# A change to a kernel

A Trainium2 kernel in raw Bass. Each change is traced through the code before it is run; then its result is given, and at the end why.

## The inputs

From the reference program:

~~~python
D_MODEL = 1024
BATCH = 1
SEQ = 1024
DEPTH = 1
CHUNK = 64
D_MIX = D_MODEL
RET_WIDTH = D_MIX // 2
RET_HEADS = 4
RET_DK = RET_WIDTH // RET_HEADS
RET_DV = RET_WIDTH // RET_HEADS
ROPE_BASE = 10000.0
GLA_WIDTH = D_MIX - RET_WIDTH
GLA_HEADS = 4
GLA_KEY_WIDTH = GLA_WIDTH // 2
GLA_DK = GLA_KEY_WIDTH // GLA_HEADS
GLA_DV = GLA_WIDTH // GLA_HEADS
GLA_GATE_RANK = 16
GLA_GATE_TAU = 16.0
D_FF = 4 * D_MODEL
LN_EPS = 1e-5
DEEPNORM_ALPHA = (2.0 * DEPTH) ** 0.25
DEEPNORM_BETA = (8.0 * DEPTH) ** -0.25
IN_SPLITS = (RET_WIDTH, RET_WIDTH, RET_WIDTH, RET_WIDTH,
             GLA_KEY_WIDTH, GLA_KEY_WIDTH, GLA_WIDTH, GLA_WIDTH, GLA_GATE_RANK)
D_IN_PROJ = sum(IN_SPLITS)
VALUE_SLOTS = (2, 6)
_first_inputs = first_inputs
_narrow_inputs = first_inputs
MEM_LEN = 256
D_MIX_2 = D_MODEL
SSD_WIDTH = D_MIX_2 // 2
SSD_HEAD_DIM = 64
SSD_HEADS = SSD_WIDTH // SSD_HEAD_DIM
SSD_GROUPS = 2
SSD_HEADS_PER_GROUP = SSD_HEADS // SSD_GROUPS
SSD_STATE = 128
SSD_CONV = 4
def setup_inputs(seed=0):
    out = dict(first_inputs(seed))
    for name, value in second_inputs(seed + 1).items():
        if name != "x":
            out[name + "_2"] = value
    return out
def setup_inputs(seed=0):
    import zlib
    import numpy as np
    out = dict(_drawn_inputs(seed))
    spreads = {}
    factors = {}
    for name, (base, spread) in spreads.items():
        noise = np.random.default_rng([zlib.crc32(name.encode()), seed]).standard_normal(out[name].shape)
        drawn = base * np.exp(spread * noise) if base else spread * noise
        out[name] = jnp.asarray(drawn.astype(out[name].dtype))
    for name, factor in factors.items():
        out[name] = (out[name] * factor).astype(out[name].dtype)
    return out
~~~

## The kernel

This version passes the check below. Parts that the changes do not touch are left out, as marked.

~~~python
from contextlib import ExitStack
import numpy as np
import concourse.bass as bass
from concourse import mybir
P = 128
SEQ = 1024
D = 1024
TT = SEQ // P
KT = D // P
HALF = 512
CHUNK = 64
EPS = 1e-5
# ... lines 13 to 17 left out
O_SCALE = 8.0
# ... lines 19 to 21 left out
F16 = mybir.dt.float16
# ... lines 23 to 45 left out
MIX2.update(dt=[(1536, 8)], s5rg=[(1544, 512)], rgg=[(2056, 256)])
def chunk_places(chunks):
    places, at = {}, 0
# ... lines 49 to 87 left out
def program(nc, I, out, block_decay):
    ctx = ExitStack()
    with ctx:
# ... lines 91 to 94 left out
        R = sb("R", [P, TT, D])
        XT = sb("XT", [P, 2, KT, SEQ], F16)
        Hf = sb("Hf", [P, 8192])
        H = Hf[:, :].bitcast(F16).rearrange("p (l k n) -> p l k n", l=2, k=KT)
        WS = sb("WS", [P, 2, 2048])
        WB = sb("WB", [P, 2, 2, 4096], F16)
        S = sb("S", [P, 15, 1024])
# ... lines 102 to 107 left out
        SM = sb("SM", [P, 88])
        PS = ctx.enter_context(nc.psum_tensor("PS", [P, 8, 512], F32))
        IDENT, LE, GT, ONES = (BASE[:, i, :] for i in range(4))
        TMP = S[:, 13:15, :].rearrange("p a n -> p (a n)").rearrange("p (q n) -> p q n", n=HALF)
# ... lines 112 to 123 left out
        corner_sum, corner_hi, corner_sums = sem("corner_sum"), sem("corner_hi"), sem("corner_sums")
        job_done = sem("job_done")
        side_done = sem("side_done")
        evac = [sem(f"evac{b}") for b in range(8)]
        tmp_full = sem("tmp_full")
        piece_done = sem("piece_done")
# ... lines 130 to 144 left out
        par_in = {n: sem(f"par_{n}") for n in ("ret", "gla", "ln1", "ln2", "rg", "s5", "iota", "ln1_2", "ln2_2", "ln3_2")}
# ... lines 146 to 155 left out
        NF = 4096 // HALF
        FAST = {"mlp1": range(2, NF), "mlp2": range(2, NF)}
# ... lines 158 to 180 left out
        def up_chunk(m, u):
            return C[m] + (2 * u - 1 if u else 0)
# ... lines 183 to 197 left out
        def form_at(m, u, form, l):
            i, a = FORM_INDEX[form], fast_slot(m, u)
            slot, i = (a, i) if i < 4 else (1 - a, i - 4)
            return WB[:, slot, l, i * 1024:(i + 1) * 1024].rearrange("p (k n) -> p k n", k=4)
        PRODUCTS = (("q21", "a12", 0), ("q11", "a11", 2), ("t1", "s1", 0), ("t2", "s2", 2), ("q22", "s4", 0),
                    ("t3", "s3", 2), ("t4", "a22", 2))
# ... lines 204 to 218 stand in the diff
        RU["mask"] = lambda h: S[:, 11, h * P:(h + 1) * P]
        RU["qdec"] = lambda h: S[:, 11, (4 + h) * P:(5 + h) * P]
        GU = {n: unit(S, i) for n, i in dict(q=0, k=1, b=2, bm=3, glr=8, kn=10).items()}
        GU.update({n: unit(R, i) for n, i in dict(eb=0, ebl=1, p1=2, p2=3, e1=4, e2=5).items()})
        GU.update(v=unit(S, 4, 2), gg=unit(R, 6, 2), on=unit(R, 4, 2), gw=S[:, 11, 512:768],
                  masks=S[:, 11, 0:512].rearrange("p (a n) -> p a n", a=4),
                  a=unit(S, 0, 4).rearrange("p (h t f n) -> p h t f n", h=2, t=TT, f=2),
                  st=unit(S, 6, 2).rearrange("p (c n) -> p c n", n=P))
# ... lines 227 to 289 left out
        VE = [Hf[:, 2048:3072], Hf[:, 6144:7168]]
# ... lines 291 to 352 left out
        res_ready = sem("res_ready")
# ... lines 354 to 393 left out
        def _(sp):
# ... lines 395 to 413 left out
            def wide_chunk(c, pieces):
                width = sum(n for _, _, n in pieces)
                for hf in range(2):
                    dst = WS[:, hf, 0:4 * width].rearrange("p (k n) -> p k n", k=4)
# ... lines 418 to 473 left out
        loaded_at = []
# ... lines 475 to 477 left out
        def _(pool):
# ... lines 479 to 489 left out
            def split_down(m, u, gated=False):
                c, slot = down_chunk(m, u), down_slot(m, u)
                if gated:
                    gate_rows(c)
                for hf in range(2):
                    pool.wait_ge(w_hi, hi_count(c) + 1 + hf)
                    n = slice(hf * 2048, (hf + 1) * 2048)
                    pool.tensor_tensor(WB[:, slot, 1, n], WS[:, hf, :], WB[:, slot, 0, n],
                                       ALU.subtract).then_inc(w_stage_free, 1)
# ... lines 499 to 509 left out
            def gate_columns(c, n):
                need_wide(pool, LATE_JOBS[n])
                row = S[:, 9, n * HALF:(n + 1) * HALF].rearrange("p (a n) -> p a n", a=1).to_broadcast([P, 4, HALF])
                for hf in range(2):
                    pool.wait_ge(w_loaded[hf], loaded_at[c])
# ... lines 515 to 517 left out
            def gate_rows(c):
                for hf in range(2):
                    row = S[:, 12, hf * HALF:(hf + 1) * HALF].rearrange("p (a n) -> p a n", a=1).to_broadcast(
                        [P, 4, HALF])
                    pool.wait_ge(w_loaded[hf], loaded_at[c])
# ... lines 523 to 525 left out
            def split_narrow(c, width):
                n = 4 * width
                for hf in range(2):
                    pool.wait_ge(w_hi, hi_count(c) + 1 + hf)
                    hi, lo = (rank_pair(hf, 0), rank_pair(hf, 1)) if c == C["glr"] else (
                        WB[:, c % 2, l, hf * n:(hf + 1) * n] for l in range(2))
                    pool.tensor_tensor(lo, WS[:, hf, 0:n], hi, ALU.subtract).then_inc(w_stage_free, 1)
# ... lines 533 to 544 left out
            def residual(tail, first, rows_at):
                pool.wait_ge(ln_rows, tail + 1)
                need_side_done(pool, SIDE[first] + 15)
                pool.wait_ge(piece_done, PIECES[first])
                for t in range(TT):
                    pool.tensor_tensor(R[:, t, :], R[:, t, :], S[:, rows_at, :], ALU.mult)
                    pool.drain()
                    pool.tensor_tensor(R[:, t, :], R[:, t, :], S[:, rows_at + 1, :], ALU.add)
                    pool.drain().then_inc(res_ready, 1)
            c = 0
            while c < N_CHUNKS:
                if c in (C["mlp1"], C["mlp2"]):
# ... lines 557 to 565 stand in the diff
                        if u in FAST[m]:
                            split_forms(m, u)
                        elif u > 1:
                            split(up_chunk(m, u) % 2, hi_count(up_chunk(m, u)) + 1)
                        split_down(m, u - 1, m == "mlp1")
                    split_down(m, NF - 1, m == "mlp1")
# ... lines 572 to 587 left out
            for t in range(TT - 1):
                pool.wait_ge(rows_ready, 8 * 6 + t + 1)
                pool.tensor_tensor(R[:, t, :], R[:, t, :], S[:, 1, :], ALU.add)
                pool.drain().then_inc(res_ready, 1)
        used_jobs = []
# ... lines 593 to 595 left out
        def _(pe):
# ... lines 597 to 622 left out
            def early_rows(c, A, t, ready=None):
                if t == 0:
                    pe.wait_ge(w_split, c + 1)
                    pe.wait_ge(piece_done, ready)
# ... lines 627 to 691 left out
            W = WB[:, C["glr"] % 2, 0, 0:256]
# ... lines 693 to 714 left out
            RU = ret_units
            def gate_job(pr, j):
                W = wide(C[f"gg{pr}"], 256)
# ... lines 718 to 724 left out
            for h in range(-1, 4):
                if h < 3:
                    pe.wait_ge(w_split, C[f"ret{h + 1}"] + 1)
                    W = wide(C[f"ret{h + 1}"])
# ... lines 729 to 799 left out
            GU = gla_units
# ... lines 801 to 803 left out
            for pr in range(2):
                pe.wait_ge(w_split, C[f"gla{pr}"] + 1)
                W = wide(C[f"gla{pr}"])
# ... lines 807 to 902 left out
            def out_projection(c0, A, src, ks=range(KT), started=False):
                for n, t in OUT_ORDER:
# ... lines 905 to 908 left out
                    W = wide(c0 + n)
# ... lines 910 to 1022 left out
            W = wide(C["z"])
# ... lines 1024 to 1044 left out
            def key_job(i):
# ... lines 1046 to 1050 left out
                W = wide(C[f"wk{n}"])
# ... lines 1052 to 1060 left out
            def value_job(i):
# ... lines 1062 to 1064 left out
                W = wide(C[f"wv{n}"])
# ... lines 1066 to 1072 left out
            for g in range(2):
                pe.wait_ge(w_split, C[f"ssd{g}"] + 1)
                W = wide(C[f"ssd{g}"])
# ... lines 1076 to 1141 left out
            W = wide(C["s5rg"])
# ... lines 1143 to 1156 left out
            W = wide(C["rgg"], 256)
# ... lines 1158 to 1193 left out
            for jj in range(8):
                tile = slice(jj * P, (jj + 1) * P)
                first, last = jj % 4 == 0, jj % 4 == 3
# ... lines 1197 to 1319 left out
        def _(act):
            J = [0]
            K = [0]
            Q = [0]
# ... lines 1324 to 1334 left out
            def to_tmp(src, func, scale=1.0, bias=0.0, extra=0):
                q = Q[0]
                Q[0] += 1
                if q >= 4:
                    act.wait_ge(piece_done, q - 3 + extra)
                return act.activation(TMP[:, q % 4, :], src, func, scale=scale, bias=bias)
# ... lines 1341 to 1349 left out
            def normalise(dst, t):
                NT[0] += 1
                act.wait_ge(norm_ready, NT[0])
                act.activation(dst, R[:, t, :], ACT.Identity, scale=SD[:, 2, t:t + 1],
                               bias=SM[:, 40 + t:41 + t]).then_inc(rows_ready, 1)
# ... lines 1355 to 1357 left out
            def round_half(slot, hf, n, loaded, used):
                if used is not None:
                    act.wait_ge(job_done, used)
                act.wait_ge(w_loaded[hf], loaded)
                act.activation(rank_pair(hf, 0) if n == 64 else WB[:, slot, 0, hf * n:(hf + 1) * n], WS[:, hf, 0:n],
                               ACT.Copy, scale=W_SCALE)
                act.activation(WS[:, hf, 0:n], WS[:, hf, 0:n], ACT.Copy, scale=W_SCALE).then_inc(w_hi, 1)
            def round_part(c, hf):
                round_half(c % 2, hf, 4 * narrow.get(c, HALF), loaded_at[c], used_jobs[c - 2] if c > 1 else None)
            def round_chunk(c):
                for hf in range(2):
                    if c in (C["out0"], C["out1"]):
                        act.wait_ge(w_gated, 2 * (c - C["out0"]) + hf + 1)
                    round_part(c, hf)
# ... lines 1372 to 1405 left out
            RU = ret_units
# ... lines 1407 to 1415 left out
            for h in range(-1, 4):
                nxt = h < 3
                if nxt:
                    if h >= 0:
                        act.wait_ge(mix_v, mv_ret(h, "rot"))
                    for j in range(4):
# ... lines 1422 to 1432 left out
                        dst, turned = (RU["qr"], RU["sw"]) if j < 2 else (RU["kr"], RU["swk"])
# ... lines 1434 to 1472 left out
            def queries_keys():
                for j in range(4):
                    b = wide_in()
                    dst = GU["q"] if j < 2 else GU["k"]
                    act.activation(dst[:, (j % 2) * HALF:(j % 2 + 1) * HALF], PS[:, b, :], ACT.Copy,
                                   scale=(0.125 if j < 2 else 1.0) * UNSCALE).then_inc(evac[b], 1)
            GU = gla_units
# ... lines 1480 to 1485 left out
            def load_x(hf):
                t = slice(4 * hf, 4 * hf + 4)
                act.dma_start(R[:, t, :], I["x"][0].rearrange("(t p) f -> p t f", p=P)[:, t, :]).then_inc(x_in[hf], 16)
            GU = gla_units
            v3 = GU["v"].rearrange("p (t n) -> p t n", t=TT)
            for pr in range(2):
# ... lines 1492 to 1496 left out
                for hf in range(2):
                    b = side_in()
                    z = GU["e1"][:, hf * HALF:(hf + 1) * HALF]
                    act.activation(z, PS[:, b, :], ACT.Identity, bias=col("gate_b", pr)).then_inc(evac[b], 1)
# ... lines 1501 to 1505 left out
                act.activation(GU["e2"], GU["e2"], ACT.Ln, bias=1.0).then_inc(mix_a, 1)
# ... lines 1507 to 1509 left out
                def values(j):
                    b = wide_in()
                    act.activation(v3[:, 2 * j:2 * j + 2, :], PS[:, b, :].rearrange("p (t n) -> p t n", t=2),
                                   ACT.Copy, scale=UNSCALE).then_inc(evac[b], 1)
# ... lines 1514 to 1526 left out
                for g in range(2):
                    b = side_in()
                    act.activation(GU["kn"][:, g * HALF:(g + 1) * HALF], PS[:, b, :],
                                   ACT.Copy).then_inc(evac[b], 1)
                round_chunk(C[("gla1", "out1")[pr]])
# ... lines 1532 to 1536 left out
                K[0] = k0 + 20
                for hh in range(2):
                    for hf in range(2):
# ... lines 1540 to 1553 stand in the diff
                    for _ in range(roots):
                        root_at(t)
                    normalise(S[:, 2 + t % 4, :] if roots == 2 else R[:, t, :], t)
# ... lines 1557 to 1564 stand in the diff
            load_x(1)
# ... lines 1566 to 1584 stand in the diff
                            setup(i)
                        act.wait_ge(job_done, j + 1)
                        q = Q[0]
# ... lines 1588 to 1600 stand in the diff
                    elif u == NF - 1 and u in fast:
                        act.wait_ge(up_done, 14 * (FAST_BASE[m] + u - 1))
                    else:
                        act.wait_ge(job_done, used_jobs[down_chunk(m, u) - 2])
                def round_down(u, hf):
                    c = down_chunk(m, u)
                    if m == "mlp1":
                        act.wait_ge(w_gated, 5 + 2 * u + hf)
                    down_free(u, hf)
                    round_half(down_slot(m, u), hf, 2048, loaded_at[c], None)
                def form_round(u, form):
                    return act.activation(form_at(m, u, form, 0), quad_stage(form), ACT.Copy)
                def up_forms(u):
                    c, at = up_chunk(m, u), FAST_BASE[m] + u - 2
                    if u == fast[0]:
                        act.wait_ge(job_done, used_jobs[up_chunk(m, u - 1)])
                    else:
                        act.wait_ge(up_done, 14 * at)
                    for hf, forms in enumerate((("q11",), ("q21", "q22"))):
                        act.wait_ge(w_loaded[hf], loaded_at[c])
                        for form in forms:
                            act.activation(form_at(m, u, form, 0), quad_stage(form), ACT.Copy, scale=W_SCALE)
                        act.drain()
# ... lines 1624 to 1632 stand in the diff
                    act.wait_ge(form_sum, 4 * at + 3)
                    form_round(u, "t3").then_inc(form_hi, 1)
                def last_form(u):
# ... lines 1636 to 1639 left out
                def fast_hidden(u):
                    at = FAST_BASE[m] + u - 2
                    def keep(i, job, f):
                        act.wait_ge(up_done, 14 * at + job + 1)
                        bank = 4 + (2 if job in (6, 7) else 0) + f
                        act.activation(kept(m, i, f), PS[:, bank, :], ACT.Copy).then_inc(up_kept, 1)
                    def squared(n):
# ... lines 1647 to 1651 left out
                        act.activation(TMP[:, q % 4, :], TMP[:, q % 4, :], ACT.Square).then_inc(tmp_full, 1)
# ... lines 1653 to 1666 left out
                    for f in range(2):
                        act.wait_ge(up_done, 14 * at + 13 + f)
                        q = Q[0]
                        to_tmp(PS[:, 6 + f, :], ACT.Relu, scale=UNSCALE * F_SCALE ** 0.5).then_inc(up_last, 1)
                        act.drain()
                        act.activation(TMP[:, q % 4, :], TMP[:, q % 4, :], ACT.Square).then_inc(tmp_full, 1)
# ... lines 1673 to 1693 left out
                def s5_setup(i):
                    if i == 1:
                        act.wait_ge(s5_free, 1)
                        s5_load(0)
                        act.activation(q(0), col("log_step", 0, 8), ACT.Exp).then_inc(s5_a, 1)
                    if i == 4:
                        act.wait_ge(s5_p, 1)
                        act.activation(q(3), q(1), ACT.Exp)
                        act.activation(q(4), q(1), ACT.Tanh, scale=0.5)
                        act.activation(q(6), q(2), ACT.Abs)
                        act.activation(q(5), q(2), ACT.Sin, scale=TWO_PI)
                        act.activation(q(7), q(2), ACT.Sin, scale=TWO_PI / 2)
                        act.drain()
                        act.activation(q(6), q(6), ACT.Sin, scale=-TWO_PI, bias=HALF_PI).then_inc(s5_a, 1)
                    if i == 7:
# ... lines 1709 to 1720 stand in the diff
                        last_form(u)
                        fast_hidden(u)
# ... lines 1723 to 1733 stand in the diff
                J[0] += 16
                if not last:
                    s5_turn(7)
                if last:
                    act.wait_ge(res_ready, 24)
                load_rows(name, lnw, lnb, 0 if last else 8)
                if last:
# ... lines 1741 to 1761 left out
            for q in range(4):
                b = side_in()
                to_tmp(PS[:, b, :], ACT.Copy, X_SCALE).then_inc(tmp_full, 1)
            act.activation(AROW, col("a_log", 0, 8), ACT.Exp)
            J[0] = ssd_wide(0, 0)
            for g in range(2):
                for f in range(4):
# ... lines 1769 to 1771 left out
                    for hf in range(2):
                        b = wide_in()
                        act.activation(RAW[n % 2][:, hf * HALF:(hf + 1) * HALF], PS[:, b, :],
                                       ACT.Copy, scale=UNSCALE).then_inc(evac[b], 1)
# ... lines 1776 to 1805 left out
                for t in range(TT):
# ... lines 1807 to 1811 left out
                    for i in {3 - g: [0], 4: [1], 6: [2], 7: [3]}.get(t, ()):
                        b = wide_in()
                        dst = (VE[i % 2][:, (i // 2) * HALF:(i // 2 + 1) * HALF] if g else
# ... lines 1815 to 1863 left out
            for i in range(2):
                for f in range(2):
                    for hf in range(2):
                        b = side_in()
                        act.activation(S[:, (2, 8)[i] + f, hf * HALF:(hf + 1) * HALF], PS[:, b, :], ACT.Sigmoid,
                                       bias=col(("rg_ba", "rg_bx")[i], f)).then_inc(evac[b], 1)
# ... lines 1870 to 1917 left out
            for f in range(2):
                for hf in range(2):
                    b = side_in()
                    act.activation(S[:, 10 + f, hf * HALF:(hf + 1) * HALF], PS[:, b, :], ACT.Sigmoid,
                                   bias=col("s5_glu_b", f)).then_inc(evac[b], 1)
# ... lines 1923 to 1938 left out
            for n in range(2):
                for hh in range(2):
                    h = 2 * n + hh
                    def head_turn(q):
                        K[0] = att_side(h, "t", q)
                        b = side_in()
                        act.activation(PTC[:, :, 2 * q * P:(2 * q + 2) * P],
                                       PS[:, b, :].rearrange("p (m n) -> p m n", m=2), ACT.Copy).then_inc(evac[b], 1)
                    for q in range(4):
# ... lines 1948 to 1967 left out
                        if h == 1 and q < 2:
                            round_part(C["wo0"], q)
                        if h == 3 and q % 2 == 0:
                            round_part(C["wo1"], q // 2)
                    head_turn(3)
                    for i in range(4):
                        K[0] = att_side(h, "o", i)
                        b = side_in()
                        to_tmp(PS[:, b, :], ACT.Copy, O_SCALE).then_inc(tmp_full, 1)
            K[0] = SIDE["wo"]
            J[0] = WIDE["wo"] + 16
# ... lines 1979 to 1985 stand in the diff
            J = [0]
            K = [0]
            Q = [0]
# ... lines 1989 to 1994 left out
            def side_in():
                k = K[0]
# ... lines 1997 to 2009 stand in the diff
            def inv_root(n, eps, at=None):
                c = slice(0, n) if at is None else slice(at, at + 1)
                var = SD[:, 0, c] if at is None else MV[:, at, 1:2]
# ... lines 2013 to 2032 left out
            for t in range(TT):
                dve.tensor_scalar(R[:, t, :], R[:, t, :], MV[:, t, 0:1], SD[:, 2, t:t + 1],
                                  ALU.subtract, ALU.mult).then_inc(rows_ready, 1)
# ... lines 2036 to 2044 left out
            def mod_evac(chunk):
                b = wide_in()
                dst, bias = mod_columns(chunk)
                return dve.scalar_tensor_tensor(dst, PS[:, b, 0:4], X_SCALE, bias, ALU.mult,
                                                ALU.add).then_inc(evac[b], 1)
            def mod_diagonal(chunk):
                b = wide_in()
                dst, bias = mod_columns(chunk)
# ... lines 2053 to 2057 left out
                return dve.scalar_tensor_tensor(dst, SM[:, 80:84], X_SCALE, bias, ALU.mult, ALU.add).then_inc(evac[b], 1)
# ... lines 2059 to 2087 left out
            def late_sum(i):
                for j in range(8):
# ... lines 2090 to 2092 left out
                    if j == 0:
                        dve.tensor_scalar(LATE_SUM, w, f, None, ALU.mult)
                    else:
# ... lines 2096 to 2106 stand in the diff
                for k in range(k0, k0 + 4):
                    b = 4 + K[0] % 4
                    K[0] += 1
                    split_piece(b, XT[:, 0, k, c], XT[:, 1, k, c])
# ... lines 2111 to 2139 left out
            RU = ret_units
# ... lines 2141 to 2155 left out
            for h in range(4):
# ... lines 2157 to 2168 left out
                for g in range(2):
                    K[0] = ret_side(h, "u", g)
                    b = side_in()
                    for u in range(4):
# ... lines 2173 to 2177 left out
                        if n == 0:
                            last = dve.tensor_copy(nxt, src)
                        else:
                            dve.drain()
                            last = dve.scalar_tensor_tensor(nxt, RU["rs"][:, n * P:(n + 1) * P], block_decay[h],
# ... lines 2183 to 2204 left out
            GU = gla_units
            dve.wait_ge(par_in["gla"], 48)
            chunks = lambda x: x.rearrange("p (c n) -> p c n", n=CHUNK)
            for pr in range(2):
# ... lines 2209 to 2235 left out
                for j in range(TT):
                    b = side_in()
                    dst = GU["a"][:, j % 2, 2 * (j // 2):2 * (j // 2) + 2, :, :]
# ... lines 2239 to 2241 left out
                for g in range(2):
                    banks = (side_in(), side_in())
                    for u in range(8):
# ... lines 2245 to 2249 left out
                        if c == 0:
                            last = dve.tensor_copy(GU["st"][:, 1, :], src)
                        else:
                            dve.drain()
                            last = dve.scalar_tensor_tensor(GU["st"][:, c + 1, :], GU["st"][:, c, :],
# ... lines 2255 to 2343 left out
            for t in range(TT):
# ... lines 2345 to 2348 left out
                for u in late_adds.get(t, ()):
                    dve.drain()
                    if u == 4:
# ... lines 2352 to 2359 stand in the diff
                def hidden(u, setup=None):
                    for j in range(8):
                        hf, f = j // 4, j % 4
                        bank = J[0] % 4
                        J[0] += 1
                        split_piece(bank, H[:, 0, 4 * (u % 2) + f, hf * HALF:(hf + 1) * HALF],
                                    H[:, 1, 4 * (u % 2) + f, hf * HALF:(hf + 1) * HALF])
                        if setup is not None:
                            setup(j)
                def split_hidden(u, n):
# ... lines 2370 to 2373 left out
                    dve.wait_ge(tmp_full, q + 1)
                    dve.tensor_copy(H[:, 0, k, c], TMP[:, q % 4, :])
                    dve.drain()
                    dve.tensor_tensor(H[:, 1, k, c], TMP[:, q % 4, :], H[:, 0, k, c], ALU.subtract).then_inc(piece_done, 1)
                def product_sum(u, n):
                    at, f = FAST_BASE[m] + u - 2, n % 2
                    bank, i, job, copy = ((4, 0, 2, 1), (4, 0, 8, 5), (6, 1, 10, 3))[n // 2]
                    if n < 2:
                        bank = 6
# ... lines 2383 to 2387 left out
                def form_sums(u, forms):
                    at = FAST_BASE[m] + u - 2
                    for form in forms:
# ... lines 2391 to 2394 left out
                        out, a, b = {"t1": ("q12", "q12", "q11"), "t2": ("q22", "q22", "t1"), "t3": ("q11", "t2", "q11"),
                                     "t4": ("q21", "q21", "t2")}[form]
# ... lines 2397 to 2449 stand in the diff
                        J[0] += 1
                        t, n = (j // 2, j % 2) if tail else (j % 8, j // 8)
# ... lines 2452 to 2454 left out
                        if between is not None:
                            between(j)
                        if tail and j % 2 == 1:
                            dve.drain()
                            (last_norm if last else lambda t: norm_rows(t, EPS))(t)
                            if j == 7 and not last:
                                columns_half(0, XT)
                for u in range(NF):
                    if u in fast:
# ... lines 2464 to 2467 left out
                        if not last and u in S5_IN_UP:
                            s5_round(S5_IN_UP[u])
                        for n in range(2, 6):
# ... lines 2471 to 2488 stand in the diff
                            if j == 9:
                                form_sums(u + 1, ("t2", "t3", "t4"))
                        if j == 6 and not last and u - 1 in S5_IN_DOWN:
                            s5_round(S5_IN_DOWN[u - 1])
                    down(u - 1, False, between)
                if not last:
                    dve.wait_ge(par_in[par], 32)
# ... lines 2496 to 2539 left out
            def s5_setup(j):
# ... lines 2541 to 2638 left out
            for g in range(2):
                for f in range(4):
# ... lines 2641 to 2647 left out
                    weight, bias = lambda k: col("conv_w", 8 * k + tile), col("conv_b", tile)
# ... lines 2649 to 2837 left out
            for part in range(2):
# ... lines 2839 to 2842 left out
                for y, hi, lo in parts:
                    dve.tensor_scalar(hi, y, M_SCALE, None, ALU.mult)
                dve.drain()
                for y, hi, lo in parts:
# ... lines 2847 to 2853 stand in the diff
                for t in range(4):
                    dve.drain()
                    gated_add(wide_job(at, 0, t), t, 0, None, False, scale)
                dve.wait_ge(par_in[par], 32)
                scale_rows().then_inc(ln_rows, 1)
                for t in range(TT):
                    dve.drain()
                    gated_add(wide_job(at, 1, t), t, 1, None, False, scale)
                    dve.drain()
                    norm_rows(t, EPS)
                    for u in late_adds.get(t, ()):
# ... lines 2865 to 2872 stand in the diff
            out_rows("ln1_2", M_SCALE)
            for h in range(4):
# ... lines 2875 to 2892 left out
                for i in range(4):
                    b = 4 + att_side(h, "o", i) % 4
                    d, hf = i // 2, i % 2
                    split_piece(b, H[:, 0, 2 * h + d, hf * HALF:(hf + 1) * HALF],
# ... lines 2897 to 2903 stand in the diff
        return np.asarray(a, np.float32).reshape(-1, P).T
    def spread(a):
# ... lines 2906 to 2926 left out
    for name, (at, n) in COLS.items():
# ... lines 2928 to 2966 left out
    I = {n: nc.dram_tensor(f"in_{n}", a.shape, F32, kind="ExternalInput").ap() for n, a in arrays.items()}
# ... lines 2968 to 2971 left out
~~~

## The check

Each version is built for the chip and then run in the instruction-level simulator with its race detector on. The run must end, and the outputs must be finite and agree with the reference within bounds. A version can fail by a data race, a semaphore race, a deadlock, NaN or inf, wrong values, a read of memory that it has not written, or a refusal by the build. The simulator fills memory that was never written with NaN and refuses most reads of bytes that still belong to an earlier tile.

## Change 1, to the kernel above

~~~diff
--- before.py
+++ after.py
@@ -204,15 +204,25 @@
         SIGN_UNITS = {"mlp1": {"s1": (2, 3), "s2": (4, 5), "s3": (6, 7), "s4": (8, 9)},
                       "mlp2": {"s1": (2, 3), "s2": (4, 5), "s3": (7, 8), "s4": (9, 10)}}
         KEPT_UNITS = {"mlp1": (10, 11), "mlp2": (11, 12)}
+        def unit(mem, i, n=1):
+            return mem[:, i:i + n, :].rearrange("p a n -> p (a n)")
+        KEPT_BLOCK = {"a11": "s3", "a12": "s4", "a21": "s1", "a22": "s2"}
+        def sum_tile(m, name, k):
+            return unit(S, SIGN_UNITS[m][name][0], 2)[:, k * HALF:(k + 1) * HALF]
         def sum_rows(m, name, l, k):
-            return S[:, SIGN_UNITS[m][name][l], :].bitcast(F16)[:, k * HALF:(k + 1) * HALF]
+            return sum_tile(m, name, k).bitcast(F16)[:, l * HALF:(l + 1) * HALF]
+        def block_tile(m, hf, k):
+            if m is None or (m == "mlp1" and hf == 1):
+                return None
+            return sum_tile(m, KEPT_BLOCK["a%d%d" % (hf + 1, k // 4 + 1)], k % 4)
         def block_rows(name, l, k):
             i, j = int(name[1]) - 1, int(name[2]) - 1
             return XT[:, l, 4 * j + k, i * HALF:(i + 1) * HALF]
+        CAST_SLOT = {"mlp1": 2, "mlp2": 1}
+        def sum_source(m, name):
+            return kept(m, *{"s1": (1, 1), "s3": (1, 0), "s2": (0, 0), "s4": (0, 1)}[name])
         def kept(m, i, f):
             return S[:, KEPT_UNITS[m][i], f * HALF:(f + 1) * HALF]
-        def unit(mem, i, n=1):
-            return mem[:, i:i + n, :].rearrange("p a n -> p (a n)")
         RU = {n: unit(S, i) for n, i in dict(qr=0, kr=1, qh=2, kh=3, sw=4, cos=5, sin=6, v=7, g0=10).items()}
         RU.update({n: unit(R, i) for n, i in dict(qd=0, kn=1, a=2, rs=3, on=4, g1=5).items()})
         RU["sw"], RU["swk"] = unit(S, 4), unit(R, 6)
@@ -557,9 +567,7 @@
                     m = "mlp1" if c == C["mlp1"] else "mlp2"
                     for u in range(2):
                         split((c + u) % 2, hi_count(c + u) + 1, 4)
-                    if m == "mlp2":
-                        residual(2, "wo", 0)
-                    else:
+                    if m == "mlp1":
                         need_wide(pool, LATE_JOBS[6])
                         need_wide(pool, LATE_JOBS[7])
                     for u in range(1, NF):
@@ -1540,14 +1548,20 @@
                         b = side_in()
                         to_tmp(PS[:, b, :], ACT.Copy, col("gla_norm", 2 * pr + hh)).then_inc(tmp_full, 1)
             barrier(3)
-            def columns_half(scale, bias):
+            def columns_half(scale, bias, m=None, hf=0):
                 for k in range(KT):
                     b = side_in()
-                    to_tmp(PS[:, b, :], ACT.Identity, scale(k), bias(k)).then_inc(tmp_full, 1)
+                    tile = block_tile(m, hf, k)
+                    if tile is None:
+                        to_tmp(PS[:, b, :], ACT.Identity, scale(k), bias(k)).then_inc(tmp_full, 1)
+                    else:
+                        Q[0] += 1
+                        act.activation(tile, PS[:, b, :], ACT.Identity, scale=scale(k), bias=bias(k)
+                                       ).then_inc(tmp_full, 1)
             def load_rows(name, w, bias, at=0):
                 act.dma_start(S[:, at, :], w.to_broadcast([P, D])).then_inc(par_in[name], 16)
                 act.dma_start(S[:, at + 1, :], bias.to_broadcast([P, D])).then_inc(par_in[name], 16)
-            def norm_tail(roots, scale, bias, first, early=False, second=True):
+            def norm_tail(roots, scale, bias, first, early=False, second=True, m=None):
                 if early:
                     round_chunk(first)
                 for t in range(TT):
@@ -1557,8 +1571,8 @@
                     if not early and t in (2, 3):
                         round_part(first, t - 2)
                     if t == 3:
-                        columns_half(scale, bias)
-                columns_half(scale, bias)
+                        columns_half(scale, bias, m, 0)
+                columns_half(scale, bias, m, 1)
                 if second:
                     round_chunk(first + 1)
             K[0] = SIDE["out"]
@@ -1566,19 +1580,23 @@
             load_rows("ln1", I["ln1_w"], I["ln1_b"])
             J[0] += 16
             norm_tail(2, lambda k: MODC[:, 3, k:k + 1], lambda k: MODC[:, 2, k:k + 1], C["mlp1"],
-                      second=False)
+                      second=False, m="mlp1")
             def mlp(m, name, lnw, lnb, last):
                 c0, fast = C[m], FAST[m]
                 s5_down, s5_up = ({}, {}) if last else (S5_IN_DOWN, S5_IN_UP)
-                def corner_cast(k, i):
-                    x, name = ((kept(m, 1, 1), "s1"), (kept(m, 1, 0), "s3"), (kept(m, 1, 1), "s2"),
-                               (kept(m, 0, 1), "s4"))[i]
-                    act.wait_ge(corner_sum, 16 * (m == "mlp2" and len(FAST["mlp1"]) > 0) + 4 * k + i + 1)
-                    act.activation(sum_rows(m, name, 0, k), x, ACT.Copy).then_inc(corner_hi, 1)
-                def hidden(setup=None, first=False, corners=None):
+                def corner_casts(slot):
+                    k = slot // 3
+                    if slot < 0 or slot % 3 != CAST_SLOT[m]:
+                        return
+                    act.wait_ge(corner_sum, 16 * (m == "mlp2") + 4 * k + 4)
+                    for name in ("s1", "s3", "s2", "s4"):
+                        act.activation(sum_rows(m, name, 0, k), sum_source(m, name), ACT.Copy).then_inc(corner_hi, 1)
+                def hidden(u, setup=None):
                     for i in range(8):
-                        if first and i == 4:
-                            round_chunk(c0 + 1)
+                        if u == 0 and i in (3, 5):
+                            round_part(c0 + 1, i // 4)
+                        if u == 1 and i in (1, 4):
+                            round_down(0, i // 4)
                         j = J[0]
                         J[0] += 1
                         if setup is not None:
@@ -1588,13 +1606,7 @@
                         to_tmp(PS[:, j % 4, :], ACT.Relu, scale=UNSCALE * F_SCALE ** 0.5)
                         act.drain()
                         act.activation(TMP[:, q % 4, :], TMP[:, q % 4, :], ACT.Square).then_inc(tmp_full, 1)
-                        if corners is not None and i >= corners:
-                            for n in ((), (0, 1), (2,), (3,))[i % 4]:
-                                corner_cast((i - corners) // 4 + (corners == 0), n)
-                def round_up(u):
-                    c = up_chunk(m, u)
-                    for hf in range(2):
-                        round_half(c % 2, hf, 2048, loaded_at[c], used_jobs[c - 2])
+                        corner_casts(8 * u + i - 4)
                 def down_free(u, hf):
                     if u + 1 in fast:
                         act.wait_ge(up_done, 14 * (FAST_BASE[m] + u - 1) + (4, 10)[hf])
@@ -1624,9 +1636,6 @@
                         act.activation(WS[:, hf, :], WS[:, hf, :], ACT.Copy, scale=W_SCALE).then_inc(form_hi, 1)
                     act.wait_ge(form_sum, 4 * at + 1)
                     form_round(u, "t1").then_inc(form_hi, 1)
-                    if u == fast[0]:
-                        corner_cast(3, 2)
-                        corner_cast(3, 3)
                     act.wait_ge(job_done, down_at[m, u - 2] + 8)
                     act.wait_ge(form_sum, 4 * at + 2)
                     form_round(u, "t2").then_inc(form_hi, 1)
@@ -1709,12 +1718,9 @@
                         act.wait_ge(s5_p, 2)
                         for k, n in enumerate((12, 9)):
                             act.dma_start(S5_LAMBDA[k].rearrange("(j p) -> p j", p=P), q(n), allow_slow_non_contiguous=True).then_inc(lambda_out, 16)
-                hidden(None if last else s5_setup, first=True, corners=4 if fast else None)
+                hidden(0, None if last else s5_setup)
                 for u in range(1, NF):
                     if u in fast:
-                        if u == fast[0]:
-                            corner_cast(3, 0)
-                            corner_cast(3, 1)
                         up_forms(u)
                         if u - 2 in s5_down:
                             s5_turn(s5_down[u - 2])
@@ -1723,11 +1729,7 @@
                         if u in s5_up:
                             s5_turn(s5_up[u])
                     else:
-                        if u > 1:
-                            round_up(u)
-                        for hf in range(2):
-                            round_down(u - 1, hf)
-                        hidden(corners=0 if fast and u == 1 else None)
+                        hidden(u)
                     J[0] += 16
                 for hf in range(2):
                     round_down(NF - 1, hf)
@@ -1979,7 +1981,7 @@
             act.wait_ge(res_ready, 16)
             load_rows("ln2_2", I["ln2_g_2"], I["ln2_b_2"])
             norm_tail(1, lambda k: col("ln2_g_2", k), lambda k: col("ln2_b_2", k), C["mlp2"],
-                      second=False)
+                      second=False, m="mlp2")
             mlp("mlp2", "ln3_2", I["ln3_g_2"], I["ln3_b_2"], True)
         @block.vector
         def _(dve):
@@ -1997,13 +1999,15 @@
                 K[0] += 1
                 dve.wait_ge(side_done, k + 1)
                 return 4 + k % 4
-            def split_piece(bank, hi, lo, extra=0):
+            def split_piece(bank, hi, lo, extra=0, tile=None):
                 q = Q[0]
                 Q[0] += 1
+                if tile is None:
+                    tile = TMP[:, q % 4, :]
                 dve.wait_ge(tmp_full, q + 1 + extra)
-                dve.tensor_copy(hi, TMP[:, q % 4, :]).then_inc(evac[bank], 1)
-                dve.drain()
-                dve.tensor_tensor(lo, TMP[:, q % 4, :], hi, ALU.subtract).then_inc(piece_done, 1)
+                dve.tensor_copy(hi, tile).then_inc(evac[bank], 1)
+                dve.drain()
+                dve.tensor_tensor(lo, tile, hi, ALU.subtract).then_inc(piece_done, 1)
             def barrier(n):
                 dve.drain().then_inc(phase_end, 1)
                 dve.wait_ge(phase_end, N_ENGINES * n)
@@ -2096,11 +2100,12 @@
                         dve.drain()
                         dve.scalar_tensor_tensor(LATE_SUM, w, f, LATE_SUM, ALU.mult, ALU.add)
                 dve.drain().then_inc(late_summed, 1)
-            def columns_half(hf, dst):
+            def columns_half(hf, dst, m=None):
                 for k in range(KT):
                     b = 4 + K[0] % 4
                     K[0] += 1
-                    split_piece(b, dst[:, 0, k, hf * HALF:(hf + 1) * HALF], dst[:, 1, k, hf * HALF:(hf + 1) * HALF])
+                    split_piece(b, dst[:, 0, k, hf * HALF:(hf + 1) * HALF], dst[:, 1, k, hf * HALF:(hf + 1) * HALF],
+                                tile=block_tile(m, hf, k))
             def quad(q):
                 k0, hf = QUADS[q]
                 c = slice(hf * HALF, (hf + 1) * HALF)
@@ -2352,8 +2357,8 @@
                         dve.wait_ge(x_in[1], 16)
                     gated_add(wide_job(at, 0, u), u, 0, 9, True, M_SCALE)
                 if t == 3:
-                    columns_half(0, XT)
-            columns_half(1, XT)
+                    columns_half(0, XT, "mlp1")
+            columns_half(1, XT, "mlp1")
             J[0] += 2 * TT
             def mlp(m, gate, par, last):
                 fast = FAST[m]
@@ -2397,53 +2402,43 @@
                         dve.drain()
                         dve.tensor_tensor(quad_stage(out), quad_stage(a), quad_stage(b),
                                           ALU.subtract).then_inc(form_sum, 1)
-                def corner_step(n):
-                    k, at = n // 12, 16 * (m == "mlp2" and len(FAST["mlp1"]) > 0) + 4 * (n // 12)
-                    a11, a12, x, y = kept(m, 0, 0), kept(m, 0, 1), kept(m, 1, 0), kept(m, 1, 1)
-                    def joined(dst, name):
+                def corner_joins(k):
+                    for name, dst in (("a21", kept(m, 1, 0)), ("a22", kept(m, 1, 1))):
                         dve.tensor_tensor(dst, block_rows(name, 0, k), block_rows(name, 1, k), ALU.add)
-                    def remainder(name, x, i):
-                        dve.wait_ge(corner_hi, at + i)
-                        dve.tensor_tensor(sum_rows(m, name, 1, k), x, sum_rows(m, name, 0, k), ALU.subtract)
-                    i = n % 12
-                    if i == 0:
+                def corner_sums_of(k, names):
+                    a11, a12 = sum_tile(m, "s3", k), sum_tile(m, "s4", k)
+                    a21, a22 = ((sum_tile(m, "s1", k), sum_tile(m, "s2", k)) if last else
+                                (kept(m, 1, 0), kept(m, 1, 1)))
+                    for name in names:
+                        x, y, op = {"s1": (a21, a22, ALU.add), "s3": (a11, a21, ALU.subtract),
+                                    "s2": (sum_source(m, "s1"), a11, ALU.subtract),
+                                    "s4": (a12, sum_source(m, "s2"), ALU.subtract)}[name]
                         dve.drain()
-                        joined(x, "a21")
-                    if i == 1:
-                        joined(y, "a22")
+                        dve.tensor_tensor(sum_source(m, name), x, y, op).then_inc(corner_sum, 1)
+                def corner_remainders(k):
+                    for i, name in enumerate(("s1", "s3", "s2", "s4")):
+                        dve.wait_ge(corner_hi, 16 * last + 4 * k + i + 1)
+                        dve.tensor_tensor(sum_rows(m, name, 1, k), sum_source(m, name), sum_rows(m, name, 0, k),
+                                          ALU.subtract)
+                    dve.drain().then_inc(corner_sums, 1)
+                def scale_residual(t):
+                    dve.tensor_tensor(R[:, t, :], R[:, t, :], S[:, 0, :], ALU.mult)
+                def corners(slot):
+                    k, i = slot // 3, slot % 3
+                    if slot < 0:
+                        return
+                    if i == 0 and last:
+                        corner_sums_of(k, ("s1", "s3", "s2", "s4"))
+                    if i == 1 and last:
+                        for t in range(2 * k, 2 * k + 2):
+                            scale_residual(t)
+                    if i == 0 and not last:
+                        corner_joins(k)
+                        corner_sums_of(k, ("s1",))
+                    if i == 1 and not last:
+                        corner_sums_of(k, ("s3", "s2", "s4"))
                     if i == 2:
-                        joined(a11, "a11")
-                    if i == 3:
-                        joined(a12, "a12")
-                    if i == 4:
-                        dve.drain()
-                        dve.tensor_tensor(y, x, y, ALU.add).then_inc(corner_sum, 1)
-                    if i == 5:
-                        dve.drain()
-                        dve.tensor_tensor(x, a11, x, ALU.subtract).then_inc(corner_sum, 1)
-                    if i == 6:
-                        remainder("s1", y, 1)
-                    if i == 7:
-                        remainder("s3", x, 2)
-                    if i == 8:
-                        dve.drain()
-                        dve.tensor_tensor(y, y, a11, ALU.subtract).then_inc(corner_sum, 1)
-                    if i == 9:
-                        dve.drain()
-                        dve.tensor_tensor(a12, a12, y, ALU.subtract).then_inc(corner_sum, 1)
-                    if i == 10:
-                        remainder("s2", y, 3)
-                    if i == 11:
-                        remainder("s4", a12, 4)
-                        dve.drain().then_inc(corner_sums, 1)
-                def first_corners(j):
-                    if not last:
-                        s5_setup(j)
-                    for n in range(3 * max(j - 4, 0), 3 * max(j - 3, 0)):
-                        corner_step(n)
-                def next_corners(j):
-                    for n in range(12 + 3 * j, 15 + 3 * j):
-                        corner_step(n)
+                        corner_remainders(k)
                 def down(u, tail, between=None):
                     for j in range(16):
                         jj = J[0]
@@ -2471,18 +2466,23 @@
                             product_sum(u, n)
                         for n in range(2, 6):
                             split_hidden(u, n)
-                    elif u < 2:
-                        hidden(u, (first_corners, next_corners)[u])
+                    else:
+                        def setup(j):
+                            if u == 0 and not last:
+                                s5_setup(j)
+                            corners(8 * u + j - 4)
+                        hidden(u, setup)
                     if u == 0:
                         continue
-                    if u == 1 and last:
-                        dve.wait_ge(res_ready, 24)
                     def between(j):
+                        if last and u == 2:
+                            r = R[:, j % 8, (j // 8) * HALF:(j // 8 + 1) * HALF]
+                            dve.drain()
+                            op = dve.tensor_tensor(r, r, S[:, 1, (j // 8) * HALF:(j // 8 + 1) * HALF], ALU.add)
+                            if j >= 8:
+                                op.then_inc(res_ready, 1)
                         if u in fast and j in (1, 2):
                             split_hidden(u, 5 + j)
-                        if fast and u == 1:
-                            for n in {0: (36, 37, 38), 1: (39, 40, 41), 4: (42, 43), 5: (44, 45), 8: (46, 47)}.get(j, ()):
-                                corner_step(n)
                         if u + 1 in fast:
                             if j == 3:
                                 form_sums(u + 1, ("t1",))
@@ -2847,7 +2847,7 @@
                     dve.scalar_tensor_tensor(lo, y, M_SCALE, hi, ALU.mult, ALU.subtract)
                 dve.drain().then_inc(s5_rows, 1)
             barrier(5)
-            def out_rows(par, scale):
+            def out_rows(par, scale, m=None):
                 if par == "ln2_2":
                     dve.wait_ge(res_ready, 16)
                 at = J[0]
@@ -2865,8 +2865,8 @@
                         dve.drain()
                         gated_add(wide_job(at, 0, u), u, 0, None, False, scale)
                     if t == 3:
-                        columns_half(0, XT)
-                columns_half(1, XT)
+                        columns_half(0, XT, m)
+                columns_half(1, XT, m)
                 J[0] += 2 * TT
             K[0] = SIDE["o2"]
             J[0] = WIDE["o2"]
@@ -2897,7 +2897,7 @@
                                 H[:, 1, 2 * h + d, hf * HALF:(hf + 1) * HALF])
             K[0] = SIDE["wo"]
             J[0] = WIDE["wo"]
-            out_rows("ln2_2", O_SCALE)
+            out_rows("ln2_2", O_SCALE, "mlp2")
             mlp("mlp2", None, "ln3_2", True)
 def packed(x):
     def columns(a):
~~~

### Trace

1. The hunks, in order.
- Layout: `sum_tile` makes four 512-wide fp32 tiles per name out of two S units; `sum_rows` becomes the hi and lo fp16 halves of one tile; `block_tile`, `CAST_SLOT` and `sum_source` are new; `unit` moves up.
- Pool: `residual(2, "wo", 0)` goes.
- ACT `columns_half` and `norm_tail`: pieces may go to a tile instead of TMP, counted on `tmp_full`.
- ACT `mlp`: casts move to `corner_casts`; rounding of c0+1 is split in two inside `hidden`, and that of down chunk 0 moves into `hidden`; `round_up` and the old casts go.
- DVE `split_piece` and `columns_half`: optional tile source.
- DVE corners: rewritten by slot, on `corner_sum`, `corner_hi`, `corner_sums`.
- DVE residual: scale in `corners`, add in `between`, `res_ready` now incremented here.
- Callers pass "mlp1" and "mlp2".

2. Layout. `unit(S, i, 2)[:, k*HALF:(k+1)*HALF]` is 512 fp32, 2048 bytes per partition; the bitcast gives 1024 fp16, l=0 the first 1024 bytes and l=1 the rest. k=0..3 fills both units exactly, and starts stay aligned. `unit` is defined before `RU` uses it. For hf=0, k=5, `block_tile` gives "a12" -> s4, tile 1; `block_rows("a12", l, 1)` is XT row 4+1, tokens 0..511. The same block, so the names agree.

3. Are the mlp1 tile units free at t=3? hf=0 writes units 6..9. `normalise` uses `S[:, 2 + t % 4, :]`, units 2..5, and `load_rows` uses 0 and 1. GLA's `st` (6,7) and `glr` (8) lie before `barrier(3)`. Unit 9 was read by `gate_columns` for out0 and out1. ACT rounds out1 only after `act.wait_ge(w_gated, ...)`, inside the GLA loop, so those reads have finished.

4. `gated_add(wide_job(at, 0, u), u, 0, 9, True, M_SCALE)` passes 9. Does it read S[:, 9], which tiles 2 and 3 of s4 overwrite while rows 4..7 remain? Its body is left out. The gate is already multiplied into the out weights by `gate_columns`; another multiply by that row would gate twice. A read is therefore unlikely, but this is not closed by a printed line.

5. mlp2 tiles: hf=0 in units 7..10, hf=1 in 2..5; `normalise` goes to R, and the rows are in 0 and 1. Earlier Pool residual reads end before `act.wait_ge(res_ready, 16)`. The attention reads precede the wo jobs on PE and DVE, and ACT has waited for `norm_ready`, which follows those jobs. No printed live unit collides.

6. TMP counting. In the tile branch `Q[0] += 1` and `tmp_full` +1; DVE still takes q, waits `q + 1 + extra`, and increments `piece_done`. With q=8..15 as tiles, a later to_tmp at q=16 waits `piece_done` 13, which still covers the last TMP user of slot 0. No `piece_done` wait is needed on tiles, since each is written once. `evac` still follows DVE's copy, which waited on ACT's read of the bank. Callers without m get None and keep TMP.

7. Corners for mlp1, k=0. Slot = 8u+j-4, so slot 0 is u=0, j=4. DVE: joins a21 -> kept(1,0), a22 -> kept(1,1); drain; s1 = kept(1,1) = a21+a22 (sum 1). Slot 1: s3 = kept(1,0) = a11-a21; s2 = kept(0,0) = s1-a11; s4 = kept(0,1) = a12-s2 (sum 4). Each has a drain in front, as the Trainium skill's VectorE page requires some separation for a same-engine read-after-write. a21 is overwritten only by s3, after s1 used it. The in-place operands coincide exactly and have no shift.

8. ACT casts at slot 2 (i=6) after `corner_sum` 4. Do they overwrite tiles still read? All four sums of that k are complete at 4k+4, so a11 and a12 of tile k are dead. DVE slot 2 waits `corner_hi` 1..4, then writes l=1 of the same tiles from `sum_source`, which survives. Middle: k=2, slots 6..8, u=1 j=2..4, waits 12 and 9..12. Last: k=3, slots 9..11, u=1 j=5..7, `corner_sum` 16, `corner_hi` 16, and the fourth `corner_sums`. The next k overwrites kept only after the remainders on the same engine and after ACT's casts, awaited by `corner_hi`.

9. mlp2: sums at slot 3k, casts at 3k+1, remainders at 3k+2. a21 and a22 come from s1 and s2 tiles; the cast waits 16+4k+4 and the remainder waits 16+4k+i+1. The first phase left both counters at 16, so they match.

10. Can the two engines block each other? ACT at i waits for sums that DVE issues after piece i-1. DVE at slot 3k+2 waits for casts that ACT issues after publishing that same piece in mlp1 and the piece before it in mlp2, so the piece is published before the cast. For mlp1 at i=6, ACT needs DVE j=5, which needs only ACT i≤5 plus the S5 steps; ACT's wait `s5_p` 2 comes at i=7, after its casts. The lines of DVE `s5_setup` are left out, but for k=0 DVE's first wait on `corner_hi` sits at j=6, as it did before. No cycle.

11. Rounding. In u=0, i=3 and 5 give hf 0 and 1 of c0+1; in u=1, i=1 and 4 give hf 0 and 1 of down 0. The `w_hi` order is unchanged, so Pool's `hi_count(c) + 1 + hf` still fits. PE's u=1 jobs need c0+1, rounded fully within u=0. `w_gated` 5 needs Pool to split c0+1 and gate down 0, neither of which waits on ACT past i=1. `down_free(0, hf)` waits for a chunk whose jobs belong to u=0, already consumed. With FAST = 2..7, `hidden` runs for u=0 and 1 only, so the missing `round_up` is never needed.

12. Residual. Scaling occurs at slots 1, 4, 7, 10 for t=0,1 up to 6,7; the last is u=1, j=6, before down(0) adds to R. Do PE transposes or ACT normalise still touch R? DVE has waited `tmp_full` for all 16 column pieces, each made after `side_done`, and those jobs follow the normalise. Closed. The removed Pool waits guarded only that Pool code.

13. The row add at u=2 runs in `between(j)` of down(1): j=0..7 half 0, j=8..15 half 1, so all of R once, each with a drain before it. Addition commutes with down(0)'s sums. `scale_rows` wrote rows 0 and 1 on DVE itself, long before.

14. `res_ready`: Pool's first 16 are awaited in `out_rows`; DVE adds 8 to reach 24; ACT then reloads units 0 and 1. Could Pool's final increments meet the 24? They wait `rows_ready` above 48, which follows the final normalisation and so DVE's eight. Ordered, and the total before the tail is still 24.

15. Weighing. The riskiest new access is ACT's early fp32 write into units 8 and 9 during mlp1's norm; step 3 clears `gate_columns`, and only the hidden body of `gated_add` remains. In-place casts over the tiles close on `corner_sum` 4k+4. No certain fault is found; the forecast is a pass.

Verdict before the run: it passes the check (chance of passing: 77 in 100).

### Result

The version passed the check. It also gave the right result on a Trainium2 chip.

## Why change 1 passed

A near version failed with a data race:

~~~text
RaceCondition: Single-core race (core 0)
READ(S) without proper synchronization with prior op WRITE(S) which is Activation instruction #317, but this READ is only synchronized with Activation instructions through #313.
Prior Instruction I-15546 : ACT Activation wait:S[corner_sum]>=2 out=[dt.float16@S_set+12288:[[30720, 128], [1, 512]]] in=[dt.float32@S_set+11264:[[15360, 128], [1, 512]], 0, 1, 0] func=ActivationFunctionType.Copy  update:S[corner_hi]++1
[cut]
~~~

From that version to this one:

~~~diff
--- before.py
+++ after.py
@@ -1589,6 +1589,6 @@
                     if slot < 0 or slot % 3 != CAST_SLOT[m]:
                         return
-                    for i, name in enumerate(("s1", "s3", "s2", "s4")):
-                        act.wait_ge(corner_sum, 16 * (m == "mlp2") + 4 * k + i + 1)
+                    act.wait_ge(corner_sum, 16 * (m == "mlp2") + 4 * k + 4)
+                    for name in ("s1", "s3", "s2", "s4"):
                         act.activation(sum_rows(m, name, 0, k), sum_source(m, name), ACT.Copy).then_inc(corner_hi, 1)
                 def hidden(u, setup=None):
~~~

The easiest place to break is the in-place cast. In mlp1 `sum_tile(m, "s3", k)` first holds a11 in fp32, and `sum_rows(m, name, 0, k)` puts the fp16 hi of s3 over its first 1024 bytes. DVE still needs a11 after s3 is formed: slot 1 runs `corner_sums_of(k, ("s3", "s2", "s4"))`, and s2 is `(sum_source(m, "s1"), a11, ALU.subtract)`.

`act.wait_ge(corner_sum, 16 * (m == "mlp2") + 4 * k + 4)` holds every cast until s4, the fourth sum, is counted. A `dve.drain()` stands before each sum, so s2's read of a11 has ended by then.

The near version waited per name, `4 * k + i + 1`. Its message shows the cast waiting `S[corner_sum]>=2`, which is s3 of k=0: input element 11264 is unit 11, `kept(m, 1, 0)`; output fp16 element 12288 is unit 6, tile 0 of s3. The reader is cut from the message, but the two versions differ only in this wait: between the second sum and the fourth, the only read of that tile is DVE's s2 sum reading a11, and in the near version nothing ordered that read against the cast.

The rule comes from the code and the message: a cast over its own source block must wait for the block's last reader. In mlp2 the same per-name wait would let the s1 cast overwrite a21 before s3 reads it (not run).

The trace in hindsight. The forecast was right. Step 8 decided it: with the wait at 4k+4, a11 and a12 of the tile are dead before any cast, and the near run shows what an earlier wait does. Step 9 carries the same count to mlp2.

Step 4 rested on the left-out `gated_add` body; the pass settles that no harmful read of unit 9 showed in the simulator. Step 10 left the DVE `s5_setup` lines unseen, and the run ended, so no deadlock arises there. Step 11 used chunk helpers that are left out, and step 13 the left-out `scale_rows` body; the outputs agreed. The right result on the chip is reported separately.

To carry over. When casts are moved in place over tiles that hold their source blocks, list every later sum that still reads each block, and check that the cast's semaphore count covers the last of them, not merely the sum being cast.
